# Adaptive-modulation pieces moved to new buffers and earlier attention steps, with the probability-transpose copies swapped between engines

A Trainium2 kernel in raw Bass, reviewed for correctness before it was run.

## The reference

~~~python
import jax, jax.numpy as jnp
from jax import lax
import numpy as np
D_MODEL = 1024
BATCH = 1
SEQ = 128
DEPTH = 2
DEC_BATCH = 1
DEC_SEQ = 512
PAST_LEN = 128
GRID_W = 64
N_HEADS = 8
N_KV_HEADS = 2
HEAD_DIM = 64
ROPE_AXIS_DIM = HEAD_DIM // 2
ROPE_THETA = 10000.0
Q_BLOCK = 128
D_ATTN = N_HEADS * HEAD_DIM
D_KV = N_KV_HEADS * HEAD_DIM
CHUNK = 128
N_SGU_GROUPS = 4
SGU_GROUP_DIM = 64
D_SGU = N_SGU_GROUPS * SGU_GROUP_DIM
CONV_WIDTH = 3
N_CONV_GROUPS = 4
D_CONV = 256
D_MIX = D_ATTN + D_SGU + D_CONV
D_IN = D_ATTN + 2 * D_KV + 2 * D_SGU + 3 * D_CONV
N_EXPERT_GROUPS = 4
EXPERTS_PER_GROUP = 4
N_EXPERTS = N_EXPERT_GROUPS * EXPERTS_PER_GROUP
TOP_K_IN_GROUP = 2
D_EXPERT = 256
EPS = 1e-6
kernel_name = 'hybrid_diffusion_parallel_heads_step'
def rms_norm(x, g):
    xf = x.astype(jnp.float32)
    y = xf * lax.rsqrt(jnp.mean(xf * xf, axis=-1, keepdims=True) + EPS)
    return (y * g.astype(jnp.float32)).astype(x.dtype)
def axial_rope_tables(n):
    rows = n // GRID_W
    row = jnp.repeat(jnp.arange(rows, dtype=jnp.float32), GRID_W)
    col = jnp.tile(jnp.arange(GRID_W, dtype=jnp.float32), rows)
    half = ROPE_AXIS_DIM // 2
    inv_freq = 1.0 / (ROPE_THETA ** (jnp.arange(half, dtype=jnp.float32) * 2.0 / ROPE_AXIS_DIM))
    ang = jnp.stack([row[:, None] * inv_freq, col[:, None] * inv_freq], axis=1)
    return jnp.cos(ang), jnp.sin(ang)
def apply_axial_rope(x, cos, sin):
    B, n, H, Dh = x.shape
    xf = x.astype(jnp.float32).reshape(B, n, H, 2, 2, ROPE_AXIS_DIM // 2)
    a = xf[..., 0, :]
    b = xf[..., 1, :]
    cs = cos[None, :, None]
    sn = sin[None, :, None]
    out = jnp.stack([a * cs - b * sn, b * cs + a * sn], axis=-2)
    return out.reshape(B, n, H, Dh).astype(x.dtype)
def block_attention(q, k, v):
    B, L, H, Dh = q.shape
    KV = k.shape[2]
    G = H // KV
    nb = L // Q_BLOCK
    qb = jnp.moveaxis(q.reshape(B, nb, Q_BLOCK, KV, G, Dh), 1, 0)
    scale = Dh ** -0.5
    def one_block(qblk):
        s = jnp.einsum('bqkgd,bmkd->bkgqm', qblk, k).astype(jnp.float32) * scale
        p = jax.nn.softmax(s, axis=-1).astype(v.dtype)
        return jnp.einsum('bkgqm,bmkd->bqkgd', p, v)
    o = lax.map(one_block, qb)
    return jnp.moveaxis(o, 0, 1).reshape(B, L, H * Dh)
def chunk_sgu(u, v, w_s, b_s):
    B, L, C = v.shape
    nc = L // CHUNK
    vr = v.reshape(B, nc, CHUNK, N_SGU_GROUPS, SGU_GROUP_DIM)
    mixed = jnp.einsum('gpq,bnqgc->bnpgc', w_s, vr) + jnp.transpose(b_s)[:, :, None]
    return u * mixed.reshape(B, L, C)
def short_gated_conv(bg, cg, xs, w):
    z = cg * xs
    zp = jnp.pad(z, ((0, 0), (1, 1), (0, 0)))
    conv = zp[:, :-2] * w[0] + zp[:, 1:-1] * w[1] + zp[:, 2:] * w[2]
    return bg * conv
def hierarchical_moe(h, rg_w, rg_b, re_w, re_b, w1, w3, w2):
    B, L, D = h.shape
    t = h.reshape(B * L, D)
    g_logits = (t @ rg_w + rg_b).astype(jnp.float32)
    g_prob = jax.nn.softmax(g_logits, axis=-1)
    g_idx = jnp.argmax(g_logits, axis=-1)
    p_g = jnp.take_along_axis(g_prob, g_idx[:, None], axis=-1)
    e_all = jnp.einsum('td,gde->tge', t, re_w) + re_b
    e_logits = jnp.take_along_axis(e_all, g_idx[:, None, None], axis=1)[:, 0].astype(jnp.float32)
    e_prob = jax.nn.softmax(e_logits, axis=-1)
    top_v, top_i = lax.top_k(e_prob, TOP_K_IN_GROUP)
    top_v = top_v / jnp.sum(top_v, axis=-1, keepdims=True)
    expert_id = g_idx[:, None] * EXPERTS_PER_GROUP + top_i
    weight = (p_g * top_v).astype(t.dtype)
    gates = jnp.sum(jax.nn.one_hot(expert_id, N_EXPERTS, dtype=t.dtype) * weight[..., None], axis=1)
    hid = jax.nn.silu(jnp.einsum('td,edf->tef', t, w1)) * jnp.einsum('td,edf->tef', t, w3)
    out = jnp.einsum('tef,efd->td', hid * gates[:, :, None], w2)
    return out.reshape(B, L, D)
def trunk_layer(x, mod, p, rope, ctx_kv):
    B, L, _ = x.shape
    shift1, scale1, gate1, shift2, scale2, gate2 = jnp.split(mod[:, None, :], 6, axis=-1)
    h = rms_norm(x, p['norm1']) * (1.0 + scale1) + shift1
    proj = h @ p['w_in']
    sizes = (D_ATTN, D_KV, D_KV, D_SGU, D_SGU, D_CONV, D_CONV, D_CONV)
    offs = [int(o) for o in np.cumsum(sizes)[:-1]]
    q, k, v, su, sv, cb, cc, cx = jnp.split(proj, offs, axis=-1)
    q = rms_norm(q.reshape(B, L, N_HEADS, HEAD_DIM), p['q_norm'])
    k = rms_norm(k.reshape(B, L, N_KV_HEADS, HEAD_DIM), p['k_norm'])
    v = v.reshape(B, L, N_KV_HEADS, HEAD_DIM)
    if rope is not None:
        q = apply_axial_rope(q, rope[0], rope[1])
        k = apply_axial_rope(k, rope[0], rope[1])
    if ctx_kv is not None:
        k_all = jnp.concatenate([k, ctx_kv[0]], axis=1)
        v_all = jnp.concatenate([v, ctx_kv[1]], axis=1)
    else:
        k_all, v_all = k, v
    attn = block_attention(q, k_all, v_all)
    sgu = chunk_sgu(su, sv, p['sgu_w'], p['sgu_b'])
    conv = short_gated_conv(cb, cc, cx, p['conv_w'])
    on = p['out_norm']
    merged = jnp.concatenate([
        rms_norm(attn, on[:D_ATTN]),
        rms_norm(sgu, on[D_ATTN:D_ATTN + D_SGU]),
        rms_norm(conv, on[D_ATTN + D_SGU:]),
    ], axis=-1)
    x = x + gate1 * (merged @ p['w_out'])
    h2 = rms_norm(x, p['norm2']) * (1.0 + scale2) + shift2
    x = x + gate2 * hierarchical_moe(h2, p['router_g_w'], p['router_g_b'], p['router_e_w'],
                                     p['router_e_b'], p['moe_w1'], p['moe_w3'], p['moe_w2'])
    return x, k, v
def setup_inputs(seed: int = 0) -> dict:
    key = jax.random.key(seed)
    ks = jax.random.split(key, 32)
    f32 = jnp.float32
    def nrm(k, shape, scale):
        return jax.random.normal(k, shape, f32) * scale
    def gain(k, shape):
        return 1.0 + 0.02 * jax.random.normal(k, shape, f32)
    D = D_MODEL
    return {
        'x_prompt': nrm(ks[0], (BATCH, SEQ, D), 1.0),
        'x_sample': nrm(ks[1], (DEC_BATCH, DEC_SEQ, D), 1.0),
        'cache_k': nrm(ks[2], (DEC_BATCH, DEPTH, PAST_LEN, N_KV_HEADS, HEAD_DIM), 1.0),
        'cache_v': nrm(ks[3], (DEC_BATCH, DEPTH, PAST_LEN, N_KV_HEADS, HEAD_DIM), 0.5),
        'c': nrm(ks[4], (DEC_BATCH, D), 1.0),
        'c_ctx': nrm(ks[5], (D,), 1.0),
        'w_ada': nrm(ks[6], (DEPTH, D, 6 * D), 0.5 * D ** -0.5),
        'b_ada': nrm(ks[7], (DEPTH, 6 * D), 0.02),
        'norm1': gain(ks[8], (DEPTH, D)),
        'w_in': nrm(ks[9], (DEPTH, D, D_IN), D ** -0.5),
        'q_norm': gain(ks[10], (DEPTH, HEAD_DIM)),
        'k_norm': gain(ks[11], (DEPTH, HEAD_DIM)),
        'sgu_w': nrm(ks[12], (DEPTH, N_SGU_GROUPS, CHUNK, CHUNK), CHUNK ** -0.5),
        'sgu_b': gain(ks[13], (DEPTH, N_SGU_GROUPS, CHUNK)),
        'conv_w': nrm(ks[14], (DEPTH, CONV_WIDTH, D_CONV), CONV_WIDTH ** -0.5),
        'out_norm': gain(ks[15], (DEPTH, D_MIX)),
        'w_out': nrm(ks[16], (DEPTH, D_MIX, D), D_MIX ** -0.5),
        'norm2': gain(ks[17], (DEPTH, D)),
        'router_g_w': nrm(ks[18], (DEPTH, D, N_EXPERT_GROUPS), D ** -0.5),
        'router_g_b': nrm(ks[19], (DEPTH, N_EXPERT_GROUPS), 0.01),
        'router_e_w': nrm(ks[20], (DEPTH, N_EXPERT_GROUPS, D, EXPERTS_PER_GROUP), D ** -0.5),
        'router_e_b': nrm(ks[21], (DEPTH, N_EXPERT_GROUPS, EXPERTS_PER_GROUP), 0.01),
        'moe_w1': nrm(ks[22], (DEPTH, N_EXPERTS, D, D_EXPERT), D ** -0.5),
        'moe_w3': nrm(ks[23], (DEPTH, N_EXPERTS, D, D_EXPERT), D ** -0.5),
        'moe_w2': nrm(ks[24], (DEPTH, N_EXPERTS, D_EXPERT, D), D_EXPERT ** -0.5),
        'final_norm': gain(ks[25], (D,)),
    }
def reference(x_prompt, x_sample, cache_k, cache_v, c, c_ctx, w_ada, b_ada, norm1, w_in,
              q_norm, k_norm, sgu_w, sgu_b, conv_w, out_norm, w_out, norm2, router_g_w,
              router_g_b, router_e_w, router_e_b, moe_w1, moe_w3, moe_w2, final_norm):
    def layer_params(l):
        return dict(norm1=norm1[l], w_in=w_in[l], q_norm=q_norm[l], k_norm=k_norm[l],
                    sgu_w=sgu_w[l], sgu_b=sgu_b[l], conv_w=conv_w[l], out_norm=out_norm[l],
                    w_out=w_out[l], norm2=norm2[l], router_g_w=router_g_w[l],
                    router_g_b=router_g_b[l], router_e_w=router_e_w[l], router_e_b=router_e_b[l],
                    moe_w1=moe_w1[l], moe_w3=moe_w3[l], moe_w2=moe_w2[l])
    xp = x_prompt
    ctx_ks = []
    ctx_vs = []
    for l in range(DEPTH):
        mod_ctx = jax.nn.silu(c_ctx)[None, :] @ w_ada[l] + b_ada[l]
        xp, k_l, v_l = trunk_layer(xp, mod_ctx, layer_params(l), None, None)
        ctx_ks.append(k_l)
        ctx_vs.append(v_l)
    y_prompt = rms_norm(xp, final_norm)
    new_cache_k = jnp.stack(ctx_ks, axis=1)
    new_cache_v = jnp.stack(ctx_vs, axis=1)
    cos, sin = axial_rope_tables(x_sample.shape[1])
    xs = x_sample
    for l in range(DEPTH):
        mod_lat = jax.nn.silu(c) @ w_ada[l] + b_ada[l]
        xs, _, _ = trunk_layer(xs, mod_lat, layer_params(l), (cos, sin),
                               (cache_k[:, l], cache_v[:, l]))
    y_sample = rms_norm(xs, final_norm)
    return (y_prompt, y_sample, new_cache_k, new_cache_v)
_drawn_inputs = setup_inputs
def setup_inputs(seed=0):
    import zlib
    import numpy as np
    out = dict(_drawn_inputs(seed))
    spreads = {}
    factors = {'cache_k': 3.337,
     'cache_v': 2.776,
     'norm1': 2.748,
     'q_norm': 8.0,
     'sgu_b': 8.0,
     'out_norm': 3.333,
     'norm2': 4.001,
     'router_g_b': 7.496,
     'router_e_b': 8.0,
     'final_norm': 2.801}
    for name, (base, spread) in spreads.items():
        noise = np.random.default_rng([zlib.crc32(name.encode()), seed]).standard_normal(out[name].shape)
        drawn = base * np.exp(spread * noise) if base else spread * noise
        out[name] = __import__('jax').numpy.asarray(drawn.astype(out[name].dtype))
    for name, factor in factors.items():
        out[name] = (out[name] * factor).astype(out[name].dtype)
    return out
~~~

## The kernel before

This version passed the check below.

Parts that the change does not touch are left out, as marked.

~~~python
from contextlib import ExitStack
import concourse.bass as bass
from concourse import mybir
P = 128
D = 1024
DEPTH = 2
NT = 5
NLT = 4
CTX = 4
TOK = NT * P
KD = D // P
NH, NKV, HD = 8, 2, 64
D_IN = 2048
NG, NE, EPG = 4, 16, 4
F = 256
EPS = 1e-6
U = 2048
N = 512
RAWS = 4
HLS = 3
PAIRS = 2 * TOK
MINB = NE
MAXB = PAIRS // P + NE
LB = MAXB
NOROW = 8192
CACHE, CTXK = 4, 5
NKEY = 6
# ... lines 28 to 32 left out
ALU = mybir.AluOpType
ACT = mybir.ActivationFunctionType
X = mybir.AxisListType.X
STREAM, START = [("ada", 0, n) for n in range(8)], [0]
# ... lines 37 to 41 left out
POS = {u: i for i, u in enumerate(STREAM)}
PER_LAYER = {
# ... lines 44 to 50 left out
    "q_hi": NT, "q_lo": NT, "qT_psum": 2 * NT, "qT": 2 * NT, "scores": NT * NH, "nmax": NT * NH, "prob": NT * NH,
    "pT_psum": NT * NH, "pT": NT * NH, "pv": 4 * NT, "oT": 4 * NT, "oT_psum": 4 * NT,
    "attn_done": 4 * NT, "ss3a": NT, "ss3b": 2 * NT, "rstd3a": NT, "rstd3b": NT, "mrg_ready": 3 * NT, "mT_psum": KD, "mT_hi": 2 * KD, "mT_lo": 2 * KD,
    "gate1_row": 32, "scale2_row": 32, "shift2_row": 32, "gate2_row": 32, "oproj_psum": 2 * NT, "oproj": 2 * NT,
# ... lines 55 to 60 left out
def build(nc, I, O):
    with ExitStack() as ctx:
        def sb(name, shape, dt=F32):
            return ctx.enter_context(nc.sbuf_tensor(name, shape, dt))
        sems = {}
        def sem(name):
            if name not in sems:
                sems[name] = ctx.enter_context(nc.semaphore(name))
            return sems[name]
        modrow = [nc.dram_tensor(f"modrow{l}", [2, 6 * D], F32, kind="Internal").ap() for l in range(DEPTH)]
        h2s = [nc.dram_tensor(f"h2s{l}", [TOK, D], F32, kind="Internal").ap() for l in range(DEPTH)]
        ys = nc.dram_tensor("ys", [MAXB * P, D], F32, kind="Internal").ap()
# ... lines 73 to 83 left out
        tabs = sb("tabs", [P, NT, 2, 2, HD])
        misc = sb("misc", [P, 1280])
        cw = misc[:, 0:768].rearrange("p (w n) -> p w n", w=3)
        sgw = misc[:, 768:1280].rearrange("p (g q) -> p g q", g=4)
        sgb = sb("sgb", [P, 4])
        rw = sb("rw", [P, KD, NG + NE])
# ... lines 90 to 107 left out
        ps = ctx.enter_context(nc.psum_tensor("ps", [P, 8, 512], F32))
        actHk = actH[:, :].rearrange("p (k t) -> p k t", k=KD)
        actLk = actL[:, :].rearrange("p (k t) -> p k t", k=KD)
        kk = actH[:, 0:3072].rearrange("p (c n) -> p c n", c=4)
        pT = [t.rearrange("p (v n) -> p v n", v=NKV) for t in (pool[:, 5120:6400], tabs[:, :, :, :, :].rearrange("p t a b d -> p (t a b d)"))]
        oT = [pool[:, c:c + P] for c in (11520, 11648)]
        qT = actL[:, 0:2048].rearrange("p (b h n) -> p b h n", b=2, h=NH)
# ... lines 115 to 120 left out
        mrg = pool[:, 0:5120].rearrange("p (t n) -> p t n", t=NT)
        aux = pool[:, 5120:10240]
        pbuf = pool[:, 10240:11776]
        kv = pool[:, 11776:13312].rearrange("p (j n) -> p j n", j=NKEY)
# ... lines 125 to 127 left out
        hf = pbuf[:, 0:1280].rearrange("p (b n) -> p b n", b=2)
        sv = aux[:, 0:1280].rearrange("p (t n) -> p t n", t=NT)
        z = aux[:, 1280:2560].rearrange("p (t n) -> p t n", t=NT)
        zp = aux[:, 2560:3840].rearrange("p (t n) -> p t n", t=NT)
        zn = aux[:, 3840:5120].rearrange("p (t n) -> p t n", t=NT)
        sgT = pbuf[:, 1024:1536].rearrange("p (g q) -> p g q", g=4)
        junk3, junk4 = aux[:, 4608:5120], aux[:, 4096:4352]
        prob = pbuf[:, 0:1280].rearrange("p (b n) -> p b n", b=2)
        grow = aux[:, 0:2048].rearrange("p (c n) -> p c n", c=2)
        arow = aux[:, 2048:4096].rearrange("p (c n) -> p c n", c=2)
        n2row = aux[:, 4096:5120]
        h2T = [r.rearrange("p (k n) -> p k n", k=KD) for r in (aux[:, 4096:5120], pool[:, 4096:5120])]
        srow = pool[:, 0:2048].rearrange("p (c n) -> p c n", c=2)
        h2b = pool[:, 2048:4096].rearrange("p (b n) -> p b n", b=2)
        otmp = pool[:, 10240:12288].rearrange("p (b n) -> p b n", b=4)
        junk2 = pool[:, 12288:13312]
        frow = tabs[:, :, :, :, :].rearrange("p t a b d -> p (t a b d)")[:, 0:D]
        piece = [misc[:, 0:N], aux[:, 2560:3072], aux[:, 2560:3072]]
        bpiece = [misc[:, N:2 * N], aux[:, 3072:3584], aux[:, 3072:3584]]
        mraw = [[raw[:, 0, :], raw[:, 1, :], raw[:, 2, :]],
                [raw[:, 3, :], pool[:, 0:2048], pool[:, 2048:4096]]]
        xg = pool[:, 9216:11264].rearrange("p (b n) -> p b n", b=2)
        hid = pool[:, 11264:11776]
        yb = pool[:, 11776:12800]
        yo = (yb, pool[:, 7168:8192])
        rt = pool[:, 11264:13312]
        used = [0]
        def tmp(*shape, dt=F32):
            n = 1
            for s_ in shape:
                n *= s_
# ... lines 159 to 174 left out
        M = tmp(2, NT, NE)
        Mb = tmp(NT, NE, dt=BF16)
        cmp4 = tmp(NE, 4)
        more, incl, base = tmp(1 + NE), tmp(NE), tmp(NE)
        q, eb, qd, own = tmp(10), tmp(10), tmp(10), tmp(10)
        first_, qb = tmp(10), tmp(10, dt=BF16)
        oneb = tmp(10, LB, dt=BF16)
        tl = tmp(10, 2, LB, dt=BF16)
        eb26 = tmp(32)
        one_r = pool[:, 10240:10880].bitcast(BF16).rearrange("p (c n) -> p c n", c=10)
        s_raw = [sem(f"raw_loaded{i}") for i in range(RAWS)]
        flat = ps[:, :, :].rearrange("p b n -> p (b n)")
        ORDER = (CTX, 0, 1, 2, 3)
        none, third = (0,) * NH, (0, 0, 2, 2, 1, 1, 1, 1)
        ADA_AT = none + third + none + third + none
        PIECE_AT = [u for u in range(NT * NH) if ADA_AT[u] and sum(ADA_AT[:u + 1]) % KD == 0]
        W_AT = {36: 8}
        def ada_bank(l, q):
            return 7 if q else 6 if l else 5
        block = ctx.enter_context(nc.Block())
        def at(name, l, n):
            return l * PER_LAYER[name] + n
        def unit_used(eng, i):
            kind, l, n = STREAM[i]
            if kind == "ada":
                eng.wait_ge(sem("ada_read"), at("ada_read", l, n + 1))
            else:
                eng.wait_ge(sem("w_lo"), at("w_lo", l, n + 1))
        def unit_loaded(eng, kind, l, n):
            i = POS[kind, l, n]
            eng.wait_ge(s_raw[i % RAWS], 16 * (i // RAWS + 1))
        def w_read(eng, l, i):
            if i % 2 == 0:
                eng.wait_ge(sem("w_used"), at("w_used", l, i // 2 + 1))
            elif i < 8:
                eng.wait_ge(sem("proj"), at("proj", l, NT * (i // 2 + 1)))
            else:
                eng.wait_ge(sem("oproj_psum"), at("oproj_psum", l, NT * (i // 2 - 3)))
        @block.sync
        def _(sp):
# ... lines 215 to 244 left out
            for l in range(DEPTH):
                for i in range(START[l], START[l + 1]):
                    kind, ll, n = STREAM[i]
                    if i == START[l] + (20 if l == 0 else 12):
# ... lines 249 to 259 left out
                        sp.dma_start(O["new_v"][0, l].rearrange("s h d -> s (h d)"), kv[:, CTXK, P:]).then_inc(sem("out_done"), 16)
                    if l > 0 and i < START[l] + RAWS:
                        sp.wait_ge(sem("moe_split_done"), at("moe_split_done", l - 1, 1))
                        sp.wait_ge(sem(f"y_in{NT - 2}"), 32 * l)
                    elif i >= RAWS:
                        unit_used(sp, i - RAWS)
                    if 3 <= i < 3 + NT:
# ... lines 267 to 358 left out
        def _(pl):
# ... lines 360 to 369 left out
            def link(ins):
                steps[0] += 1
                ins.then_inc(sem("pool_step"), 1)
                pl.wait_ge(sem("pool_step"), steps[0])
            def rstd(src, dst, n, width, ready, count, done):
                pl.wait_ge(ready, count)
                link(pl.tensor_scalar(dst, src, 1.0 / width, EPS, ALU.mult, ALU.add))
                pl.tensor_tensor(dst, dst, nhalf[:, 0:n], ALU.pow).then_inc(done, 1)
            def row(ap):
                return ap.partition_broadcast(P)
            def bias_in(l, q):
                if q == 1:
                    pl.wait_ge(sem("conv_done"), at("conv_done", l, 1))
                elif q == 2:
                    pl.wait_ge(sem("piece_done"), at("piece_done", l, q))
                for j in range(4):
                    c = q * U + j * N
                    pl.dma_start(bpiece[q][32 * j:32 * j + 32, :], I["b_ada"][l, c:c + N].partition_broadcast(32)).then_inc(sem("bias_in"), 16)
            def piece_out(l, q):
                pl.wait_ge(sem("piece_done"), at("piece_done", l, q + 1))
                for j in range(4):
                    c = q * U + j * N
                    pl.dma_start(modrow[l][:, c:c + N], piece[q][32 * j:32 * j + 2, :]).then_inc(sem("piece_out"), 16)
            def rstd1(l):
                for t in range(NT):
                    rstd(stat[:, t:t + 1], stat[:, 8 + t:9 + t], 1, D, sem("ss1"), at("ss1", l, t + 1), sem("rstd1"))
            bias_in(0, 0)
            rstd1(0)
            first = pairs = 0
            for l in range(DEPTH):
                pl.wait_ge(sem("hT_psum"), at("hT_psum", l, KD))
                pl.memset(zp[:, :, :], 0.0).then_inc(sem("zpn_zero"), 1)
                pl.memset(zn[:, :, :], 0.0).then_inc(sem("zpn_zero"), 1)
                for i in range(2 * NT):
                    n = NH if i < NT else NKV
                    c = 8 * (i % 2)
                    rstd(stat[:, 16 + c:16 + c + n], stat[:, 32 + c:32 + c + n], n, HD, sem("ssqk"), at("ssqk", l, i + 1), sem("rqk"))
                tap = lambda w: cw[:, w, :].unsqueeze(1).to_broadcast([P, NT, 256])
                pl.wait_ge(sem("shifted"), at("shifted", l, 96))
                pl.wait_ge(sem("taps_loaded"), at("taps_loaded", l, 32))
                link(pl.tensor_tensor(zp[:, :, :], zp[:, :, :], tap(0), ALU.mult))
                link(pl.tensor_tensor(z[:, :, :], z[:, :, :], tap(1), ALU.mult))
                link(pl.tensor_tensor(zn[:, :, :], zn[:, :, :], tap(2), ALU.mult))
                link(pl.tensor_tensor(z[:, :, :], z[:, :, :], zp[:, :, :], ALU.add))
                link(pl.tensor_tensor(z[:, :, :], z[:, :, :], zn[:, :, :], ALU.add))
                pl.tensor_tensor(mrg[:, :, 768:], mrg[:, :, 768:], z[:, :, :], ALU.mult).then_inc(sem("conv_done"), 1)
                def attn_stats(t):
                    pl.wait_ge(sem("ss3a"), at("ss3a", l, t + 1))
                    c = 32 + 3 * t
                    link(pl.tensor_scalar(stat[:, c:c + 1], stat[:, c:c + 1], 1.0 / 512, EPS, ALU.mult, ALU.add))
                    pl.tensor_tensor(stat[:, c + 16:c + 17], stat[:, c:c + 1], nhalf[:, 0:1], ALU.pow).then_inc(sem("rstd3a"), 1)
                def rest_stats(t):
                    pl.wait_ge(sem("ss3b"), at("ss3b", l, 2 * t + 2))
                    c = 33 + 3 * t
                    link(pl.tensor_scalar(stat[:, c:c + 2], stat[:, c:c + 2], 1.0 / 256, EPS, ALU.mult, ALU.add))
                    pl.tensor_tensor(stat[:, c + 16:c + 18], stat[:, c:c + 2], nhalf[:, 0:2], ALU.pow).then_inc(sem("rstd3b"), 1)
                bias_in(l, 1)
                rest_stats(0)
                attn_stats(0)
                piece_out(l, 1)
                bias_in(l, 2)
                rest_stats(1)
                attn_stats(1)
                rest_stats(2)
                attn_stats(2)
                piece_out(l, 2)
                pl.wait_ge(sem("piece_out"), at("piece_out", l, 128))
                for c in range(2):
                    pl.dma_start(arow[:, c, :], row(modrow[l][c, 4 * D:5 * D])).then_inc(sem("scale2_row"), 16)
                rest_stats(3)
                rest_stats(4)
                attn_stats(3)
                attn_stats(4)
# ... lines 443 to 451 left out
                if l + 1 < DEPTH:
                    bias_in(l + 1, 0)
                for t in range(NT):
                    xs = x[:, t, 0:N]
# ... lines 456 to 500 left out
        def _(act):
# ... lines 502 to 521 left out
            for l in range(DEPTH):
                def split_hi(i):
                    unit_loaded(act, "w", l, i)
                    if i >= HLS:
                        w_read(act, l, i - HLS)
                    act.activation(wH[:, i % HLS, :], raw[:, POS["w", l, i] % RAWS, :], ACT.Copy).then_inc(sem("w_hi"), 1)
                split_hi(0)
                for k in range(KD):
# ... lines 530 to 538 left out
                    act.wait_ge(sem("h_full"), at("h_full", l, 2 * k + 2))
                    act.activation(actHk[:, k, :], hf[:, k % 2, :], ACT.Copy).then_inc(sem("h_hi"), 1)
                    if k == 2:
                        split_hi(1)
                split_hi(2)
                def q_hi(t):
                    act.wait_ge(sem("q_final"), at("q_final", l, ORDER[t] + 1))
                    if t:
                        act.wait_ge(sem("qT_psum"), at("qT_psum", l, 2 * t))
                    act.activation(qhl[:, :, 0, :], mrg[:, ORDER[t], 0:512].rearrange("p (h d) -> p h d", h=NH), ACT.Copy
                                   ).then_inc(sem("q_hi"), 1)
                def keys_out(j):
                    act.wait_ge(sem("kT_psum"), at("kT_psum", l, j + 1))
                    act.activation(kk[:, :, j * P:(j + 1) * P], ps[:, 4 + j % 2, :].rearrange("p (c n) -> p c n", c=4),
                                   ACT.Copy).then_inc(sem("kk"), 1)
                act.wait_ge(sem("params_loaded"), at("params_loaded", l, 15 * 16))
                done = 3
                for gi in range(4 * NT):
                    nb, t = divmod(gi, NT)
                    bank = ps[:, gi % 8, :]
                    if t == 0:
                        while done < min(8, 2 * nb + 4):
                            split_hi(done)
                            done += 1
                    if nb == 3 and t == 0:
                        act.wait_ge(sem("k_final"), at("k_final", l, NT))
                        w_read(act, l, 5)
                        kf = kv[:, :, 0:P].rearrange("p j (v d) -> p j v d", v=NKV)
                        for v in range(NKV):
                            act.activation(kdup[0][:, :, v, :, :], kf[:, :, v, :].unsqueeze(2).to_broadcast([P, NKEY, 2, HD]), ACT.Copy
                                           ).then_inc(sem("k_hi"), 1)
                        act.wait_ge(sem("front_used"), at("front_used", l, 1))
                        q_hi(0)
                        act.wait_ge(sem("sgT_psum"), at("sgT_psum", l, 1))
                        act.activation(sgT[:, :, :].rearrange("p g q -> p (g q)"), ps[:, 6, :], ACT.Copy).then_inc(sem("sgT_ready"), 1)
                        keys_out(0)
                        keys_out(1)
                    act.wait_ge(sem("proj"), at("proj", l, gi + 1))
                    free = sem("proj_read")
                    if nb == 0:
                        act.activation(mrg[:, t, 512:1024], bank, ACT.Square).then_inc(sem("sq"), 1)
                        act.activation(mrg[:, t, 0:512], bank, ACT.Copy).then_inc(free, 1)
                    elif nb == 1:
                        j = t if t < CTX else CTXK
                        act.wait_ge(sem("ssqk"), at("ssqk", l, t + 1))
                        act.activation(mrg[:, t, 768:768 + P], bank[:, 0:P], ACT.Square).then_inc(sem("sq"), 1)
                        act.activation(kv[:, j, :], bank[:, 0:256], ACT.Copy).then_inc(sem("kv_raw"), 1)
                        act.activation(mrg[:, t, 512:768], bank[:, 256:512], ACT.Copy).then_inc(free, 1)
                    elif nb == 2:
                        act.wait_ge(sem("ssqk"), at("ssqk", l, NT + t + 1))
                        act.activation(sv[:, t, :], bank[:, 0:256], ACT.Copy).then_inc(sem("sv_raw"), 1)
                        act.activation(mrg[:, t, 768:1024], bank[:, 256:512], ACT.Copy).then_inc(free, 1)
                    else:
                        act.activation(z[:, t, :], bank[:, 0:256], ACT.Copy).then_inc(free, 1)
                for j in range(2, NKEY):
                    keys_out(j)
                def q_out(t, r):
                    act.wait_ge(sem("qT_psum"), at("qT_psum", l, 2 * t + r + 1))
                    act.activation(qT[:, t % 2, 4 * r:4 * r + 4, :].rearrange("p h n -> p (h n)"), ps[:, 7, :], ACT.Copy
                                   ).then_inc(sem("qT"), 1)
                def oT_out(p):
                    act.wait_ge(sem("pv"), at("pv", l, p + 1))
                    if p >= 2:
                        act.wait_ge(sem("oT_psum"), at("oT_psum", l, p - 1))
                    act.activation(oT[p % 2], ps[:, 6, 0:P], ACT.Copy).then_inc(sem("oT"), 1)
                act.wait_ge(sem("kT_psum"), at("kT_psum", l, NKEY))
                def square(t, a, b, c):
# ... lines 606 to 613 left out
                    if t == 0:
                        act.wait_ge(sem("conv_done"), at("conv_done", l, 1))
                        act.wait_ge(sem("sgu_done"), at("sgu_done", l, 4))
                    else:
                        act.wait_ge(sem("ss3b"), at("ss3b", l, 2 * t))
                    square(t, 512, 768, 33 + 3 * t)
                    act.wait_ge(sem("ss3b"), at("ss3b", l, 2 * t + 1))
                    square(t, 768, 1024, 34 + 3 * t)
                q_out(0, 0)
                q_out(0, 1)
                q_hi(1)
                for u in range(NT * NH + 4):
                    if u % 2 == 0 and 2 <= u < NT * NH + 2:
                        w = u - 2
                        keys = 5 * P if w >= NH else P
                        act.wait_ge(sem("pT_psum"), at("pT_psum", l, w + 1))
                        if w >= 4:
                            act.wait_ge(sem("pv"), at("pv", l, w // 2 - 1))
                        act.activation(pT[w // 2 % 2][:, 0, 0:keys], flat[:, 4 * N:4 * N + keys], ACT.Copy).then_inc(sem("pT"), 1)
                    elif u % 2 and u >= 5:
                        oT_out((u - 5) // 2)
                    if u < NT * NH:
                        t, h = divmod(u, NH)
                        keys = 5 * P if t else P
                        act.wait_ge(sem("nmax"), at("nmax", l, u + 1))
                        if u >= 2:
                            act.wait_ge(sem("pT_psum"), at("pT_psum", l, u - 1))
                        act.activation(prob[:, u % 2, 0:keys], flat[:, 2 * N * (u % 2):2 * N * (u % 2) + keys], ACT.Exp, bias=nmax[:, u % 2:u % 2 + 1],
                            accum_out=rsum[:, u % 16:u % 16 + 1]).then_inc(sem("prob"), 1)
                    if u in W_AT:
                        split_hi(W_AT[u])
                    if u == NLT * NH + 5:
                        rest_squares(NT - 1)
                    if u == NLT * NH + 6:
                        attn_square(NLT - 1)
                    if u % NH == 4 and u > NH:
                        rest_squares(u // NH - 1)
                    if u < NLT * NH:
                        t, h = divmod(u, NH)
                        if h < 2:
                            q_out(t + 1, h)
                        if h == 6 and t:
                            attn_square(t - 1)
                        if h == 2 and t + 2 < NT:
                            q_hi(t + 2)
                attn_square(NT - 1)
                for k in range(KD):
                    act.wait_ge(sem("mT_psum"), at("mT_psum", l, k + 1))
                    on = cols[:, k:k + 1]
                    act.activation(actHk[:, k, 0:512], ps[:, 5 + 2 * (k % 2), :], ACT.Identity, scale=on).then_inc(sem("mT_hi"), 1)
                    act.activation(actHk[:, k, 512:640], ps[:, 6, 0:P], ACT.Identity, scale=on).then_inc(sem("mT_hi"), 1)
                    if k == 1:
                        split_hi(9)
                for i in range(10, 12):
                    split_hi(i)
                act.wait_ge(sem("out_done"), 32 * (l + 1))
                def mean_square(t, half):
                    act.wait_ge(sem("x_attn" if half else "x_half"), at("x_attn" if half else "x_half", l, t + 1))
                    if half or t:
                        act.wait_ge(sem("ss2"), at("ss2", l, NT * half + t))
                    c = t if half else 16 + t
                    act.activation(junk2[:, 0:N], x[:, t, half * N:half * N + N], ACT.Square, scale=D ** -0.5,
                                   accum_out=stat[:, c:c + 1]).then_inc(sem("ss2"), 1)
                def h2_store(t):
                    act.wait_ge(sem("h2"), at("h2", l, t + 1))
                    act.dma_start(h2s[l][t * P:(t + 1) * P, :], h2b[:, t % 2, :]).then_inc(sem(f"h2_stored{t % 2}"), 16)
                def h2T_out(t):
# ... lines 681 to 684 left out
                    act.activation(h2T[t % 2].rearrange("p k n -> p (k n)"), ps[:, b0:b0 + 2, :].rearrange("p b n -> p (b n)"),
                                   ACT.Copy).then_inc(sem("h2T"), 1)
                def m_split(i, parity, pair):
                    act.wait_ge(sem(f"m_raw{i}{parity}"), (pair + 1) * (32 if i < 2 else 16))
                    act.activation(wH[:, i, :], mraw[parity][i], ACT.Copy).then_inc(sem(f"m_hi{i}"), 1)
                for t in range(NT):
                    mean_square(t, 0)
# ... lines 692 to 717 left out
                def x_hi(h, b):
                    act.wait_ge(sem("m_tx"), b * 2 + h + 1)
                    act.activation(actH[:, N * h:N * h + N], ps[:, 1 + h, :], ACT.Copy).then_inc(sem("m_xh"), 1)
                def silu(b, parity):
                    act.wait_ge(sem("m_w13"), b * 2 + 2)
                    act.activation(hid[:, 0:F], ps[:, 6 * parity, 0:F], ACT.Silu).then_inc(sem("m_sg"), 1)
                def block_body(b, parity, pair, left):
                    m_split(2, parity, pair)
                    act.wait_ge(sem("m_th"), b + 1)
                    act.activation(hTH.rearrange("p k n -> p (k n)"), ps[:, 3, 0:F], ACT.Copy).then_inc(sem("m_hh"), 1)
                    if left >= 2:
                        x_hi(0, b + 2)
# ... lines 730 to 736 left out
                    act.wait_ge(sem(f"m_ys{parity}"), pair * 16 + 16)
                    act.activation(yo[parity], ps[:, 4:6, :].rearrange("p b n -> p (b n)"), ACT.Copy).then_inc(sem("m_y"), 1)
                act.wait_ge(sem("ctl_ready"), at("ctl_ready", l, 1))
                h = act.value_load(ctl[0:1, 0:1], min_val=MINB // 2 - 2, max_val=MAXB // 2 - 2) + 1
# ... lines 741 to 773 left out
        def _(dve):
# ... lines 775 to 780 left out
                return ap.unsqueeze(len(ap.shape)).to_broadcast([*ap.shape, n])
            def mid(ap, n):
                return ap.unsqueeze(1).to_broadcast([P, n, *ap.shape[1:]])
            dve.memset(cpad[:, 2 * KD:], 0.0).then_inc(sem("cpad_zero"), 1)
            dve.wait_ge(sem("consts_loaded"), 48)
            dve.tensor_copy(upper[:, :], rt[:, 0:P]).then_inc(sem("upper_ready"), 1)
            dve.tensor_copy(iota[:, :], rt[:, P:2 * P]).then_inc(sem("upper_ready"), 1)
            dve.memset(ones[:, :], 1.0).then_inc(sem("upper_ready"), 1)
            dve.wait_ge(sem("upper_ready"), 3)
            def piece_add(l, q):
                dve.wait_ge(sem("ada_read"), at("ada_read", l, KD * (q + 1)))
                dve.wait_ge(sem("bias_in"), at("bias_in", l, 64 * (q + 1)))
                if q == 2:
                    dve.wait_ge(sem("piece_out"), at("piece_out", l, 64))
                elif l:
                    dve.wait_ge(sem("piece_out"), at("piece_out", l, 0))
                dve.tensor_tensor(piece[q], ps[:, ada_bank(l, q), :], bpiece[q], ALU.add).then_inc(sem("piece_done"), 1)
            def modc_out(l):
                dve.wait_ge(sem("modc_psum"), at("modc_psum", l, 1))
                for i in range(4):
                    dve.tensor_copy(modc[:, :, :].rearrange("p (j i) c -> p i j c", i=4)[:, i],
                                    ps[:, 7, i * P:(i + 1) * P].rearrange("p (j r) -> p j r", r=32)[:, :, 0:2]).then_inc(sem("modc_in"), 1)
                dve.wait_ge(sem("modc_in"), 4 * (l + 1))
                if l == 0:
                    dve.wait_ge(sem("norm1_loaded"), 16 * DEPTH)
                dve.scalar_tensor_tensor(out=modc[:, KD:, :], in0=modc[:, KD:, :], scalar=1.0,
                                         in1=bc(cols[:, KD * (1 + l):KD * (2 + l)], 2), op0=ALU.add, op1=ALU.mult
# ... lines 808 to 815 left out
            for l in range(DEPTH):
                def split_lo(i):
                    dve.wait_ge(sem("w_hi"), at("w_hi", l, i + 1))
                    dve.tensor_tensor(wL[:, i % HLS, :], raw[:, POS["w", l, i] % RAWS, :], f32(wH[:, i % HLS, :]),
                                      ALU.subtract).then_inc(sem("w_lo"), 1)
                split_lo(0)
                for k in range(KD):
                    dve.wait_ge(sem("h_hi"), at("h_hi", l, k + 1))
                    dve.tensor_tensor(actLk[:, k, :], hf[:, k % 2, :], f32(actHk[:, k, :]), ALU.subtract
                                      ).then_inc(sem("h_lo"), 1)
                    if k == 2:
                        split_lo(1)
                split_lo(2)
                dve.wait_ge(sem("params_loaded"), at("params_loaded", l, 15 * 16))
                link(dve.tensor_scalar(gains[:, 0, :], gains[:, 0, :], float(HD) ** -0.5, None, ALU.mult))
# ... lines 831 to 843 left out
                for gi in range(4 * NT):
                    nb, t = divmod(gi, NT)
                    if t == 0:
                        while done < min(8, 2 * nb + 4):
                            split_lo(done)
                            done += 1
                    if nb == 3 and t == 0:
                        kf = kv[:, :, 0:P].rearrange("p j (v d) -> p j v d", v=NKV)
                        for v in range(NKV):
# ... lines 853 to 856 left out
                    if nb < 2:
                        H = NH if nb == 0 else NKV
                        final = "q_final" if nb == 0 else "k_final"
                        j = t if t < CTX else CTXK
                        W = H * HD
# ... lines 862 to 882 left out
                        dve.wait_ge(sem(final), at(final, l, t + 1))
                    elif nb == 3:
                        dve.wait_ge(sem("proj_read"), at("proj_read", l, gi + 1))
                        dve.tensor_tensor(z[:, t, :], z[:, t, :], ps[:, gi % 8, 256:512], ALU.mult
# ... lines 887 to 913 left out
                    dve.wait_ge(sem("rstd3a"), at("rstd3a", l, t + 1))
                    dve.wait_ge(sem("attn_done"), at("attn_done", l, 4 * t + 4))
                    scale_branch(t, 0)
                q_lo(1)
                for u in range(NT * NH + 4):
                    if u < NT * NH:
                        t, h = divmod(u, NH)
                        keys = 5 * P if t else P
                        dve.wait_ge(sem("scores"), at("scores", l, u + 1))
                        if u >= 2:
                            dve.wait_ge(sem("prob"), at("prob", l, u - 1))
                        dve.tensor_reduce(nmax[:, u % 2:u % 2 + 1], flat[:, 2 * N * (u % 2):2 * N * (u % 2) + keys], X, ALU.max, negate=True).then_inc(sem("nmax"), 1)
                    if u % 2 and 3 <= u < NT * NH + 2:
                        w = u - 2
                        keys = 5 * P if w >= NH else P
                        dve.wait_ge(sem("pT_psum"), at("pT_psum", l, w + 1))
                        if w >= 4:
                            dve.wait_ge(sem("pv"), at("pv", l, w // 2 - 1))
                        dve.tensor_copy(pT[w // 2 % 2][:, 1, 0:keys], flat[:, 4 * N:4 * N + keys]).then_inc(sem("pT"), 1)
                    if u % 2 and u >= 5:
                        pair_out((u - 5) // 2)
                    if u in W_AT:
                        split_lo(W_AT[u])
                    if u >= 16 and u % 8 == 0:
                        normalise_rest(u // 8 - 2)
                        normalise_attn(u // 8 - 2)
                    if u == NT * NH:
                        normalise_rest(NT - 1)
                    if u < NLT * NH:
                        t, h = divmod(u, NH)
                        if h == 2 and t + 2 < NT:
                            q_lo(t + 2)
                    if u in PIECE_AT:
                        piece_add(l, 1 + PIECE_AT.index(u))
                normalise_attn(NT - 1)
                for k in range(KD):
                    dve.wait_ge(sem("mT_hi"), at("mT_hi", l, 2 * k + 2))
                    on = cols[:, k:k + 1]
                    dve.scalar_tensor_tensor(out=actLk[:, k, 0:512], in0=ps[:, 5 + 2 * (k % 2), :], scalar=on, in1=f32(actHk[:, k, 0:512]),
                                             op0=ALU.mult, op1=ALU.subtract).then_inc(sem("mT_lo"), 1)
                    dve.scalar_tensor_tensor(out=actLk[:, k, 512:640], in0=ps[:, 6, 0:P], scalar=on,
                                             in1=f32(actHk[:, k, 512:640]), op0=ALU.mult, op1=ALU.subtract
                                             ).then_inc(sem("mT_lo"), 1)
                    if k == 1:
                        split_lo(9)
                for i in range(10, 12):
                    split_lo(i)
                dve.wait_ge(sem("scale2_row"), at("scale2_row", l, 32))
                dve.wait_ge(sem("norm2_row"), at("norm2_row", l, 16))
                for c in range(2):
                    dve.scalar_tensor_tensor(out=arow[:, c, :], in0=arow[:, c, :], scalar=1.0, in1=n2row,
                                             op0=ALU.add, op1=ALU.mult).then_inc(sem("a2_row"), 1)
                dve.wait_ge(sem("gate1_row"), at("gate1_row", l, 32))
                dve.wait_ge(sem("mT_psum"), at("mT_psum", l, KD))
                for t in range(NT):
                    dve.wait_ge(sem("oproj_psum"), at("oproj_psum", l, t + 1))
                    if t >= 4:
# ... lines 971 to 1152 left out
        def _(pe):
# ... lines 1154 to 1172 left out
            def modc_cols(l):
                pe.wait_ge(sem("piece_done"), at("piece_done", l, 1))
                for i in range(4):
                    m = pe.transpose(ps[:, 7, i * P:(i + 1) * P], piece[0][:, i * P:(i + 1) * P], ident[:, :])
# ... lines 1177 to 1181 left out
            for l in range(DEPTH):
# ... lines 1183 to 1201 left out
                for i in range(8):
                    nb, half = divmod(i, 2)
                    for k in range(4):
# ... lines 1205 to 1221 left out
                        if nb == 3 and kt == 4:
# ... lines 1223 to 1225 left out
                            for g in range(4):
                                m = pe.transpose(ps[:, 6, g * P:(g + 1) * P], sgw[:, g, :], ident[:, :])
                            m.then_inc(sem("sgT_psum"), 1)
                        if nb == 3 and kt in (5, 6):
                            pe.wait_ge(sem("k_lo"), at("k_lo", l, NKV))
# ... lines 1231 to 1250 left out
                for u in range(NT * NH + 4):
# ... lines 1252 to 1264 left out
                    if 2 <= u < NT * NH + 2:
# ... lines 1266 to 1268 left out
                        if w:
                            pe.wait_ge(sem("pT"), at("pT", l, w))
                        for c in range(nk):
                            m = pe.transpose(ps[:, 4 + c // 4, (c % 4) * P:(c % 4) * P + P], prob[:, w % 2, c * P:(c + 1) * P], ident[:, :])
# ... lines 1273 to 1277 left out
                    if u % 2 == 0 and u >= 4:
                        p = u // 2 - 2
                        pe.wait_ge(sem("pT"), at("pT", l, 2 * p + 2))
                        if p:
                            pe.wait_ge(sem("attn_done"), at("attn_done", l, p))
# ... lines 1283 to 1288 left out
                    if u < NLT * NH:
                        t, h = divmod(u, NH)
                        if h < 2:
                            if h == 0 and t:
                                pe.wait_ge(sem("piece_done"), at("piece_done", l, 1 + sum(p_ < u for p_ in PIECE_AT)))
                            q_round(t + 1, h)
                        elif h == 2:
# ... lines 1296 to 1432 left out
def shape_constants():
# ... lines 1434 to 1448 left out
    pcon[:, 30:40] = np.tile(np.arange(NT) * 128 - NOROW, 2)
# ... lines 1450 to 1454 left out
    return {
        "k_ident": np.eye(P, dtype=np.float32),
        "k_iota": np.tile(np.arange(P, dtype=np.float32), (P, 1)),
# ... lines 1458 to 1461 left out
_OUTS = [("y_prompt", (1, 128, 1024)), ("y_sample", (1, 512, 1024)),
         ("new_k", (1, 2, 128, 2, 64)), ("new_v", (1, 2, 128, 2, 64))]
def kernel(**inputs):
# ... lines 1465 to 1469 left out
    for name, a in {**inputs, **shape_constants()}.items():
        a = np.ascontiguousarray(a)
        arrays[f"in_{name}"] = a
        I[name] = nc.dram_tensor(f"in_{name}", a.shape, mybir.dt.from_np(a.dtype), kind="ExternalInput").ap()
    for name, shape in _OUTS:
        O[name] = nc.dram_tensor(f"out_{name}", shape, F32, kind="ExternalOutput").ap()
# ... lines 1476 to 1479 left out
~~~

## The change

The change takes the second modulation piece out of the convolution scratch and builds it in place over the SGU weights, which are dead once they have been transposed. Its bias load no longer waits for the convolution, its matmuls move to the first attention tile, and the third piece moves from the fourth tile to the third. VectorE now copies the even transposed probability blocks and ScalarE the odd ones, after its `oT_out`. The split of output-projection unit 9 moves into the attention loop, so less work is left after attention.

~~~diff
--- before.py
+++ after.py
@@ -141,10 +141,10 @@
         h2b = pool[:, 2048:4096].rearrange("p (b n) -> p b n", b=2)
         otmp = pool[:, 10240:12288].rearrange("p (b n) -> p b n", b=4)
         junk2 = pool[:, 12288:13312]
         frow = tabs[:, :, :, :, :].rearrange("p t a b d -> p (t a b d)")[:, 0:D]
-        piece = [misc[:, 0:N], aux[:, 2560:3072], aux[:, 2560:3072]]
-        bpiece = [misc[:, N:2 * N], aux[:, 3072:3584], aux[:, 3072:3584]]
+        piece = [misc[:, 0:N], misc[:, 768:1280], aux[:, 2560:3072]]
+        bpiece = [misc[:, N:2 * N], misc[:, 768:1280], aux[:, 3072:3584]]
         mraw = [[raw[:, 0, :], raw[:, 1, :], raw[:, 2, :]],
                 [raw[:, 3, :], pool[:, 0:2048], pool[:, 2048:4096]]]
         xg = pool[:, 9216:11264].rearrange("p (b n) -> p b n", b=2)
         hid = pool[:, 11264:11776]
@@ -185,11 +185,11 @@
         s_raw = [sem(f"raw_loaded{i}") for i in range(RAWS)]
         flat = ps[:, :, :].rearrange("p b n -> p (b n)")
         ORDER = (CTX, 0, 1, 2, 3)
         none, third = (0,) * NH, (0, 0, 2, 2, 1, 1, 1, 1)
-        ADA_AT = none + third + none + third + none
+        ADA_AT = (0, 0, 1, 1, 1, 1, 2, 2) + none + third + none + none
         PIECE_AT = [u for u in range(NT * NH) if ADA_AT[u] and sum(ADA_AT[:u + 1]) % KD == 0]
-        W_AT = {36: 8}
+        W_AT = {33: 8, 37: 9}
         def ada_bank(l, q):
             return 7 if q else 6 if l else 5
         block = ctx.enter_context(nc.Block())
         def at(name, l, n):
@@ -378,11 +378,11 @@
             def row(ap):
                 return ap.partition_broadcast(P)
             def bias_in(l, q):
                 if q == 1:
+                    pl.wait_ge(sem("sgT_psum"), at("sgT_psum", l, 1))
+                elif q == 2:
                     pl.wait_ge(sem("conv_done"), at("conv_done", l, 1))
-                elif q == 2:
-                    pl.wait_ge(sem("piece_done"), at("piece_done", l, q))
                 for j in range(4):
                     c = q * U + j * N
                     pl.dma_start(bpiece[q][32 * j:32 * j + 32, :], I["b_ada"][l, c:c + N].partition_broadcast(32)).then_inc(sem("bias_in"), 16)
             def piece_out(l, q):
@@ -403,8 +403,9 @@
                 for i in range(2 * NT):
                     n = NH if i < NT else NKV
                     c = 8 * (i % 2)
                     rstd(stat[:, 16 + c:16 + c + n], stat[:, 32 + c:32 + c + n], n, HD, sem("ssqk"), at("ssqk", l, i + 1), sem("rqk"))
+                bias_in(l, 1)
                 tap = lambda w: cw[:, w, :].unsqueeze(1).to_broadcast([P, NT, 256])
                 pl.wait_ge(sem("shifted"), at("shifted", l, 96))
                 pl.wait_ge(sem("taps_loaded"), at("taps_loaded", l, 32))
                 link(pl.tensor_tensor(zp[:, :, :], zp[:, :, :], tap(0), ALU.mult))
@@ -422,13 +423,12 @@
                     pl.wait_ge(sem("ss3b"), at("ss3b", l, 2 * t + 2))
                     c = 33 + 3 * t
                     link(pl.tensor_scalar(stat[:, c:c + 2], stat[:, c:c + 2], 1.0 / 256, EPS, ALU.mult, ALU.add))
                     pl.tensor_tensor(stat[:, c + 16:c + 18], stat[:, c:c + 2], nhalf[:, 0:2], ALU.pow).then_inc(sem("rstd3b"), 1)
-                bias_in(l, 1)
+                bias_in(l, 2)
                 rest_stats(0)
+                piece_out(l, 1)
                 attn_stats(0)
-                piece_out(l, 1)
-                bias_in(l, 2)
                 rest_stats(1)
                 attn_stats(1)
                 rest_stats(2)
                 attn_stats(2)
@@ -622,17 +622,17 @@
                 q_out(0, 0)
                 q_out(0, 1)
                 q_hi(1)
                 for u in range(NT * NH + 4):
-                    if u % 2 == 0 and 2 <= u < NT * NH + 2:
+                    if u % 2 and u >= 5:
+                        oT_out((u - 5) // 2)
+                    if u % 2 and 3 <= u < NT * NH + 2:
                         w = u - 2
                         keys = 5 * P if w >= NH else P
                         act.wait_ge(sem("pT_psum"), at("pT_psum", l, w + 1))
                         if w >= 4:
                             act.wait_ge(sem("pv"), at("pv", l, w // 2 - 1))
-                        act.activation(pT[w // 2 % 2][:, 0, 0:keys], flat[:, 4 * N:4 * N + keys], ACT.Copy).then_inc(sem("pT"), 1)
-                    elif u % 2 and u >= 5:
-                        oT_out((u - 5) // 2)
+                        act.activation(pT[w // 2 % 2][:, 1, 0:keys], flat[:, 4 * N:4 * N + keys], ACT.Copy).then_inc(sem("pT"), 1)
                     if u < NT * NH:
                         t, h = divmod(u, NH)
                         keys = 5 * P if t else P
                         act.wait_ge(sem("nmax"), at("nmax", l, u + 1))
@@ -661,10 +661,8 @@
                     act.wait_ge(sem("mT_psum"), at("mT_psum", l, k + 1))
                     on = cols[:, k:k + 1]
                     act.activation(actHk[:, k, 0:512], ps[:, 5 + 2 * (k % 2), :], ACT.Identity, scale=on).then_inc(sem("mT_hi"), 1)
                     act.activation(actHk[:, k, 512:640], ps[:, 6, 0:P], ACT.Identity, scale=on).then_inc(sem("mT_hi"), 1)
-                    if k == 1:
-                        split_hi(9)
                 for i in range(10, 12):
                     split_hi(i)
                 act.wait_ge(sem("out_done"), 32 * (l + 1))
                 def mean_square(t, half):
@@ -789,11 +787,9 @@
             dve.wait_ge(sem("upper_ready"), 3)
             def piece_add(l, q):
                 dve.wait_ge(sem("ada_read"), at("ada_read", l, KD * (q + 1)))
                 dve.wait_ge(sem("bias_in"), at("bias_in", l, 64 * (q + 1)))
-                if q == 2:
-                    dve.wait_ge(sem("piece_out"), at("piece_out", l, 64))
-                elif l:
+                if l:
                     dve.wait_ge(sem("piece_out"), at("piece_out", l, 0))
                 dve.tensor_tensor(piece[q], ps[:, ada_bank(l, q), :], bpiece[q], ALU.add).then_inc(sem("piece_done"), 1)
             def modc_out(l):
                 dve.wait_ge(sem("modc_psum"), at("modc_psum", l, 1))
@@ -922,15 +918,15 @@
                         dve.wait_ge(sem("scores"), at("scores", l, u + 1))
                         if u >= 2:
                             dve.wait_ge(sem("prob"), at("prob", l, u - 1))
                         dve.tensor_reduce(nmax[:, u % 2:u % 2 + 1], flat[:, 2 * N * (u % 2):2 * N * (u % 2) + keys], X, ALU.max, negate=True).then_inc(sem("nmax"), 1)
-                    if u % 2 and 3 <= u < NT * NH + 2:
+                    if u % 2 == 0 and 2 <= u < NT * NH + 2:
                         w = u - 2
                         keys = 5 * P if w >= NH else P
                         dve.wait_ge(sem("pT_psum"), at("pT_psum", l, w + 1))
                         if w >= 4:
                             dve.wait_ge(sem("pv"), at("pv", l, w // 2 - 1))
-                        dve.tensor_copy(pT[w // 2 % 2][:, 1, 0:keys], flat[:, 4 * N:4 * N + keys]).then_inc(sem("pT"), 1)
+                        dve.tensor_copy(pT[w // 2 % 2][:, 0, 0:keys], flat[:, 4 * N:4 * N + keys]).then_inc(sem("pT"), 1)
                     if u % 2 and u >= 5:
                         pair_out((u - 5) // 2)
                     if u in W_AT:
                         split_lo(W_AT[u])
@@ -953,10 +949,8 @@
                                              op0=ALU.mult, op1=ALU.subtract).then_inc(sem("mT_lo"), 1)
                     dve.scalar_tensor_tensor(out=actLk[:, k, 512:640], in0=ps[:, 6, 0:P], scalar=on,
                                              in1=f32(actHk[:, k, 512:640]), op0=ALU.mult, op1=ALU.subtract
                                              ).then_inc(sem("mT_lo"), 1)
-                    if k == 1:
-                        split_lo(9)
                 for i in range(10, 12):
                     split_lo(i)
                 dve.wait_ge(sem("scale2_row"), at("scale2_row", l, 32))
                 dve.wait_ge(sem("norm2_row"), at("norm2_row", l, 16))
~~~

## The check

The check is the build for the chip, then a run in the instruction-level simulator with its race detector on. The run must end, and the outputs must be finite and agree with the reference within bounds. The ways it can end:

A. it passes
B. a data race: two accesses to the same memory (SBUF, PSUM or DRAM) that nothing orders, a PSUM bank conflict among them
C. a semaphore race: a wait that different increments can meet, or an increment or clear that is not ordered with a wait and can change what the wait sees
D. deadlock or hang: instructions wait on each other for ever, whether the build finds the cycle, the simulator stops, or the run times out
E. NaN or inf turns up in an output or on the way
F. wrong values: finite, but they differ from the reference by more than the check allows
G. a read of memory that was never written or still holds another tile's data, or an access out of bounds
H. the build refuses the kernel: no space, an operand or instruction that the hardware rules do not allow, or a check of the builder such as low-precision accumulation
I. the chip stops the program with an error

## The review, before the run

**Schedules.** The new `ADA_AT` sums to 8 at u=7 and to 16 at u=23, so `PIECE_AT = [7, 23]`. PE's bank 7 guard `1 + sum(p_ < u ...)` then asks for `piece_done` 2 at u=8 and u=16, and 3 at u=24. DVE supplies these at u=7 and u=23. `q_round` uses bank 7 only at h<2, and the ada units start at h=2. No cycle found; the hidden body under `elif h == 2` should be the wait for `qT`.

**piece[1] over sgw.** Both `piece[1]` and `bpiece[1]` are `misc[:, 768:1280]`.
- The visible readers of `sgw` are the four PE transposes, and the last one increments `sgT_psum`. `bias_in(l, 1)` waits for that count. `cw` ends at column 768, so the taps survive.
- The in-place add uses identical patterns and is safe.
- `piece_out(l, 1)` reads the buffer after `piece_done` 2. Pool waits for `piece_out` 128 before `bias_in(l+1, 0)` writes columns 512:1024. The next `sgw` load already had to follow that use.
- Pool blocking on `sgT_psum` before `shifted` cannot deadlock, because PE makes those transposes inside the nb=3 projection that `shifted` needs anyway.

**piece[2] over zp.** `bias_in(l, 2)` waits for `conv_done`, after the linked reads of `zp`. Dropping DVE's `piece_out` 64 wait is fine, since the two pieces no longer share memory.

**pT swap.** DVE copies w=0,2..38 and ACT copies w=1,3..39, so 40 increments match `PER_LAYER`. PE waits `pT >= w` before each transpose, so the alternating increments stay ordered. Slot reuse still waits for `pv`. ACT runs `oT_out` before its copy, so PE's `oT` transpose does not wait behind it. Banks 4, 5 and 6 stay serialised.

**Weight split.** Unit 9 takes slot 0 after unit 6, and `w_read` asks for `w_used` 4, reached in projection. Unit 8 takes slot 2 after the `kT_psum` wait. Both are still split once per layer.

**bias_in counts: the doubtful place.** Each call issues four DMAs of +16 on one shared semaphore. In layer 0 the totals are 64, 128 and 192. DVE's `piece_add(l, q)` waits `64 * (q + 1)`.
- Before the change, `bias_in(l, 2)` waited `piece_done` 2, so DVE had already consumed the q=1 load before any q=2 DMA existed.
- Now q=2 waits only for `conv_done`, which Pool itself raises. Nothing between the two calls waits for the q=1 DMAs to land: `shifted`, `taps_loaded` and the links concern other data.
- DVE reaches its 128 wait only at u=7, and nothing orders that wait before the q=2 issue. All eight DMAs may be outstanding together.
- With 64 from q=0, three q=1 completions (48) and one q=2 completion (16), the count is 128 while one q=1 quarter of `bpiece[1]` is still unwritten. The wait can be met by different sets of increments.
- Sharing Pool's queue does not repair this. The Trainium skill's page "DMA: Bandwidth & Descriptors" says two in-flight DMAs sharing a semaphore can satisfy the earlier one's count early, and asks for one semaphore per in-flight slot.
- Other parts of the kernel follow that rule: `raw_loaded{i}`, `h2_stored{t%2}`, `m_raw{i}{parity}`.

In practice Pool's six convolution operations probably give q=1 time to land, so simulated values would likely be right. The race detector should still object, because the order comes from timing alone. It passes only if the detector treats one queue's DMAs as completing in order.

**Numerics and initialisation.** The same operations run on the same values, and all 128 partitions of `bpiece[1]` are loaded.

Least trust: the `bias_in(l, 2)` guard against the 128 wait in `piece_add(l, 1)`.

A 0.29, B 0.08, C 0.55, D 0.04, E 0.005, F 0.02, G 0.005, H 0.005, I 0.005.

Forecast: C.

## The result

The version failed with a semaphore race.

~~~text
SemaphoreRace: DVE (I-3276) waits for semaphore $146 bias_in >= 128, which can be met by Pool (I-910) (incremented it to 80), Pool (I-911) (incremented it to 96), Pool (I-912) (incremented it to 112), Pool (I-913) (incremented it to 128) and also by Pool (I-928) (incremented it to 144), Pool (I-929) (incremented it to 160), Pool (I-930) (incremented it to 176), Pool (I-931) (incremented it to 192): on hardware the wait may pass after either.
~~~

## The repair

A later version passed the same check. Against the failing version:

~~~diff
--- before.py
+++ after.py
@@ -418,21 +418,21 @@
                     pl.wait_ge(sem("ss3a"), at("ss3a", l, t + 1))
                     c = 32 + 3 * t
                     link(pl.tensor_scalar(stat[:, c:c + 1], stat[:, c:c + 1], 1.0 / 512, EPS, ALU.mult, ALU.add))
                     pl.tensor_tensor(stat[:, c + 16:c + 17], stat[:, c:c + 1], nhalf[:, 0:1], ALU.pow).then_inc(sem("rstd3a"), 1)
                 def rest_stats(t):
                     pl.wait_ge(sem("ss3b"), at("ss3b", l, 2 * t + 2))
                     c = 33 + 3 * t
                     link(pl.tensor_scalar(stat[:, c:c + 2], stat[:, c:c + 2], 1.0 / 256, EPS, ALU.mult, ALU.add))
                     pl.tensor_tensor(stat[:, c + 16:c + 18], stat[:, c:c + 2], nhalf[:, 0:2], ALU.pow).then_inc(sem("rstd3b"), 1)
+                piece_out(l, 1)
                 bias_in(l, 2)
                 rest_stats(0)
-                piece_out(l, 1)
                 attn_stats(0)
                 rest_stats(1)
                 attn_stats(1)
                 rest_stats(2)
                 attn_stats(2)
                 piece_out(l, 2)
                 pl.wait_ge(sem("piece_out"), at("piece_out", l, 128))
                 for c in range(2):
                     pl.dma_start(arow[:, c, :], row(modrow[l][c, 4 * D:5 * D])).then_inc(sem("scale2_row"), 16)
~~~

## Why

**The fault.** All three bias loads of a layer count on one semaphore. `bias_in` issues four DMAs per call, each ending in `.then_inc(sem("bias_in"), 16)`, so a call adds 64. DVE waits in `piece_add` with `at("bias_in", l, 64 * (q + 1))`.

In layer 0, q=0 brings the count to 64. The four DMAs of q=1 bring it to 80, 96, 112 and 128, which are I-910 to I-913 in the message. The four of q=2 bring it to 144, 160, 176 and 192, which are I-928 to I-931. The wait for 128 is the one in `piece_add(0, 1)`.

That wait means "the q=1 bias has landed" only if no q=2 increment can arrive before all four of q=1 have. The earlier version ensured this twice:

- `bias_in(l, 2)` began with `pl.wait_ge(sem("piece_done"), at("piece_done", l, q))`, that is, it waited for the second piece to be added.
- `piece_out(l, 1)` stood before `bias_in(l, 2)` in Pool's program, and it opens with a wait for the same `piece_done` count of 2.

The change removed both. The guard of q=2 became `conv_done`, which is enough for the memory: `aux[:, 3072:3584]` lies in the convolution scratch. `bias_in(l, 2)` moved ahead of `rest_stats(0)` and `piece_out(l, 1)`.

Pool raises `conv_done` itself and now goes on to issue q=2. DVE reaches the 128 wait only at u=7, the first entry of `PIECE_AT`. No line between the two calls makes Pool wait for that step, or for the q=1 DMAs to land. Eight DMAs may be in flight together, and a sum of 128 can contain increments of q=2. The old wait had protected a shared buffer and also kept the two generations of the count apart. Splitting the buffer removed only the first need.

**The repair.** It moves one line: `piece_out(l, 1)` now stands before `bias_in(l, 2)`. Its first statement, `pl.wait_ge(sem("piece_done"), at("piece_done", l, q + 1))`, waits for 2 with q=1. DVE raises that count with the add that follows its 128 wait. Every q=2 DMA is therefore issued after the wait has passed, and only the four DMAs of q=1 can carry the count from 64 to 128.

This is a cure, because a real order now exists; it does not merely quiet the check. The other printed lines of the repair are context. `rest_stats(0)` keeps its place after `bias_in(l, 2)`.

The earlier wait makes no cycle. DVE adds the second piece at u=7 and first runs `normalise_rest` at u=16, so it does not need Pool's `rest_stats(0)` beforehand. The `conv_done` guard stays.

One semaphore per piece would also separate the counts and let q=2 load early (not run).

**What stays open.** The message names layer 0 only. The same code runs in layer 1, but no report for it is shown. No run shows a wrong value from this race, or what the later q=2 load costs in time.

## On a chip

Yes, it could do harm: the Trainium skill's page "DMA: Bandwidth & Descriptors" says that two DMAs in flight on one semaphore can fill an earlier one's count before its data has landed, and reports stale reads from this on trn2. By the code, DVE could then add old SGU weights in place of bias, or a late bias DMA could overwrite the finished sum, because `piece[1]` and `bpiece[1]` are the same bytes; values among columns 2048 to 4095 of the modulation (gate1 and shift2) would be wrong. No chip run is shown.

## The review in hindsight

The forecast was right. The deciding step was to count the shared semaphore per call and then ask what holds back the next call: "Nothing between the two calls waits for the q=1 DMAs to land". It compared the old guard with the new one and saw that `conv_done` comes from Pool itself. It also placed DVE's wait at u=7.

One real gap: it named only the removed `piece_done` guard. The move of `bias_in(l, 2)` ahead of `piece_out(l, 1)` took away a second wait for the same count. With `piece_out(l, 1)` still in front of `bias_in(l, 2)` the order would have survived, and the repair puts it back there. The review discussed `piece_out(l, 1)` only as a reader of the buffer.

Its hedge that one queue's DMAs might count as completing in order was answered by the tool: the detector did not accept queue order.

## What to carry to other kernels

When a change gives two loads separate buffers and drops the wait between them, ask what else that wait ordered. If the loads still share a semaphore, check what keeps the second load's increments from meeting the consumer's wait on the first. Issue on the same DMA queue does not provide that order. Follow moved calls as well as deleted waits, since a call moved ahead of another may lose the order that the other's wait gave it.
